# A change to a kernel

A Trainium2 kernel in raw Bass. Each change is traced through the code before it is run; then its result is given, and at the end why.

## The inputs

From the reference program:

~~~python
D_MODEL = 1024
BATCH = 1
SEQ = 512
DEPTH = 2
DEC_BATCH = 8
DEC_SEQ = 1
PAST_LEN = 1024
PAGE_SIZE = 128
N_EVEN = (DEPTH + 1) // 2
N_ODD = DEPTH // 2
A_WIDTH = D_MODEL // 2
DH_A = 128
H_A = A_WIDTH // DH_A
DK_B = 128
DV_B = 128
H_B = (D_MODEL // 2) // DK_B
PROJ_SPLITS = (A_WIDTH, 2 * A_WIDTH, 3 * A_WIDTH, 3 * A_WIDTH + H_B * DK_B,
               3 * A_WIDTH + 2 * H_B * DK_B, 3 * A_WIDTH + 2 * H_B * DK_B + H_B * DV_B)
N_PROJ = 3 * A_WIDTH + 2 * H_B * DK_B + 2 * H_B * DV_B
DILATED = ((128, 1), (512, 4), (2048, 16))
W_MAX = 2048
Q_BLOCK = 128
NUM_BUCKETS = 32
MAX_DISTANCE = 2048
HGRN_CHUNK = 64
POOL_WINDOWS = (2, 4, 8, 16)
POOL_GROUP = D_MODEL // 4
POOL_KEEP = 15
N_GROUPS = 4
EXPERTS_PER_GROUP = 8
N_EXPERTS = 32
TOP_K = 2
D_EXPERT = 512
MOE_BLOCK = 128
MOE_BLOCK_SMALL = 8
EPS = 1e-6
kernel_name = 'hybrid_dilated_hgrn2_pool_hmoe_step'
_drawn_inputs = setup_inputs
def setup_inputs(seed: int = 0) -> dict:
    key = jax.random.key(seed)
    ks = jax.random.split(key, 23)
    f32 = jnp.float32
    l_buf = min(W_MAX, PAST_LEN)
    def nrm(k, shape, scale):
        return jax.random.normal(k, shape, f32) * scale
    return {
        'x_prompt': nrm(ks[0], (BATCH, SEQ, D_MODEL), 1.0),
        'x_sample': nrm(ks[1], (DEC_BATCH, DEC_SEQ, D_MODEL), 1.0),
        'cache_win_k': nrm(ks[2], (N_EVEN, DEC_BATCH, l_buf, H_A, DH_A), 1.0),
        'cache_win_v': nrm(ks[3], (N_EVEN, DEC_BATCH, l_buf, H_A, DH_A), 1.0),
        'state_hgrn': nrm(ks[4], (N_EVEN, DEC_BATCH, H_B, DK_B, DV_B), 0.3),
        'state_pool': nrm(ks[5], (N_ODD, DEC_BATCH, POOL_KEEP, D_MODEL), 1.0),
        'rel_bias': nrm(ks[6], (NUM_BUCKETS, H_A), 0.5),
        'norm_mix': 1.0 + nrm(ks[7], (DEPTH, D_MODEL), 0.05),
        'norm_ffn': 1.0 + nrm(ks[8], (DEPTH, D_MODEL), 0.05),
        'norm_final': 1.0 + nrm(ks[9], (D_MODEL,), 0.05),
        'w_in': nrm(ks[10], (N_EVEN, D_MODEL, N_PROJ), D_MODEL ** -0.5),
        'w_out': nrm(ks[11], (N_EVEN, A_WIDTH + H_B * DV_B, D_MODEL), (A_WIDTH + H_B * DV_B) ** -0.5),
        'hgrn_lb': nrm(ks[12], (N_EVEN + 1, H_B * DK_B), 0.5),
        'hgrn_gnorm': 1.0 + nrm(ks[13], (N_EVEN, DV_B), 0.05),
        'pool_w': nrm(ks[14], (N_ODD, len(POOL_WINDOWS), POOL_GROUP, POOL_GROUP), POOL_GROUP ** -0.5),
        'pool_scale': 1.0 + nrm(ks[15], (N_ODD, D_MODEL), 0.05),
        'moe_wg_group': nrm(ks[16], (DEPTH, D_MODEL, N_GROUPS), D_MODEL ** -0.5),
        'moe_bg_group': nrm(ks[17], (DEPTH, N_GROUPS), 0.01),
        'moe_wg_exp': nrm(ks[18], (DEPTH, D_MODEL, N_EXPERTS), D_MODEL ** -0.5),
        'moe_bg_exp': nrm(ks[19], (DEPTH, N_EXPERTS), 0.01),
        'moe_w1': nrm(ks[20], (DEPTH, N_EXPERTS, D_MODEL, D_EXPERT), D_MODEL ** -0.5),
        'moe_w3': nrm(ks[21], (DEPTH, N_EXPERTS, D_MODEL, D_EXPERT), D_MODEL ** -0.5),
        'moe_w2': nrm(ks[22], (DEPTH, N_EXPERTS, D_EXPERT, D_MODEL), D_EXPERT ** -0.5),
    }
def setup_inputs(seed=0):
    import zlib
    import numpy as np
    out = dict(_drawn_inputs(seed))
    spreads = {}
    factors = {'moe_bg_group': 3.428, 'moe_bg_exp': 2.817}
    for name, (base, spread) in spreads.items():
        noise = np.random.default_rng([zlib.crc32(name.encode()), seed]).standard_normal(out[name].shape)
        drawn = base * np.exp(spread * noise) if base else spread * noise
        out[name] = __import__('jax').numpy.asarray(drawn.astype(out[name].dtype))
    for name, factor in factors.items():
        out[name] = (out[name] * factor).astype(out[name].dtype)
    return out
~~~

## The kernel

This version passes the check below. Parts that the changes do not touch are left out, as marked.

~~~python
from contextlib import ExitStack
import numpy as np
import concourse.bass as bass
from concourse import mybir
ALU = mybir.AluOpType
ACT = mybir.ActivationFunctionType
F32 = mybir.dt.float32
I32 = mybir.dt.int32
U32 = mybir.dt.uint32
AX = mybir.AxisListType
P = 128
D = 1024
KC = D // P
SEQ = 512
NT = SEQ // P
NB = 8
TILES = NT + 1
TOK = SEQ + NB
HEADS = 4
DH = 128
AW = HEADS * DH
NPROJ = 7 * AW
PAST = 1024
NG = 4
EPG = 8
NE = 32
FE = 512
FC = FE // P
CAP = 64
NOV = 2 * TOK // (CAP + 1)
SLOTS = (NE + NOV) * CAP
THR = (TOK + CAP - 1) // CAP
EPS = 1e-6
SCALE = DH ** -0.5
PIECE = 4096
RING = 6
NEG = -1e30
BRANCHES = ((128, 1), (512, 4), (2048, 16))
BUCKETS = 32
MAXD = 2048
WINDOWS = (2, 4, 8, 16)
KEEP = 15
LEVELS = (128, 64, 32, 16)
ROWW = 640
NDEC = 257
def rows_of(t):
    return P if t < NT else NB
def shape_constants():
    def bucket(d):
        big = 16 + np.floor(np.log(np.maximum(d, 1) / 16) / np.log(MAXD / 16) * 16).astype(np.int32)
        return np.where(d < 16, d, np.minimum(big, BUCKETS - 1))
    def columns(dist):
        dist = np.asarray(dist)
        ok = dist >= 0
        d = np.where(ok, dist, 0)
        mult = sum(((d % s == 0) & (d <= w) & ok).astype(np.int32) for w, s in BRANCHES)
        out = np.zeros((BUCKETS + 1, len(d)), np.float32)
        out[bucket(d), np.arange(len(d))] = mult > 0
        out[BUCKETS] = np.where(mult > 0, np.log(np.maximum(mult, 1)), NEG)
        return out
    prompt = columns(SEQ - 1 - np.arange(ROWW))
    p = np.arange(P)
    near = P - p
# ... lines 64 to 71 left out
    reset = np.broadcast_to((np.arange(SEQ) % P != 0).astype(np.float32), (P, SEQ))
    one = lambda a: np.broadcast_to(np.asarray(a, np.float32), (P, len(a)))
    valid = np.stack([(p < rows_of(k)) for k in range(TILES)], 1)
    square = np.concatenate([np.eye(P), np.ones((P, P)), s < t], 1)
    small = np.concatenate([one(np.arange(NE)), one(np.arange(NE) * CAP), one((np.arange(THR) + 1) * CAP), valid,
                            np.ones((P, NE))], 1)
    masks = np.concatenate(levels + [reset], 1)
    pool = np.zeros((P, 3, len(WINDOWS), P), np.float32)
    for g, w in enumerate(WINDOWS):
        own = ((s <= t) & (t - s < w)).astype(np.float32)
        before = (P + t - s < w).astype(np.float32)
        pool[:, 0, g] = own / np.minimum(w, t + 1) - np.eye(P)
        pool[:, 1, g] = own / w - np.eye(P)
        pool[:, 2, g] = before / w
    state = np.zeros((P, 2, len(WINDOWS), NB), np.float32)
    for g, w in enumerate(WINDOWS):
        for b in range(NB):
            state[b * KEEP + KEEP - (w - 1):(b + 1) * KEEP, 0, g, b] = 1 / w
            state[b, 1, g, b] = 1 / w - 1
    pools = np.concatenate([pool.reshape(P, -1), state.reshape(P, -1)], 1)
    return {k: np.ascontiguousarray(v, dtype=np.float32) for k, v in
            (("c_onehot", onehot), ("c_square", square), ("c_small", small), ("c_masks", masks), ("c_pool", pools))}
def build(nc, a, outs, consts):
    (y_prompt, y_sample, k_prompt, v_prompt, s_prompt, p_prompt, k_sample, v_sample, s_sample, p_sample) = outs
    slot_x = nc.dram_tensor("slot_x", (SLOTS, D), F32, kind="Internal").ap()
    slot_y = nc.dram_tensor("slot_y", (SLOTS, D), F32, kind="Internal").ap()
    bias_rows = nc.dram_tensor("bias_rows", (HEADS, P, ROWW), F32, kind="Internal").ap()
    with ExitStack() as ctx:
        ring = ctx.enter_context(nc.sbuf_tensor("ring", [P, RING, PIECE], F32))
        ARENA = 28600
        arena = ctx.enter_context(nc.sbuf_tensor("arena", [P, ARENA], F32))
        ps = ctx.enter_context(nc.psum_tensor("ps", [P, 8, 512], F32))
        def sem(name):
            return ctx.enter_context(nc.semaphore(name))
        def at(lo, *shape):
            n = int(np.prod(shape))
            assert lo + n <= ARENA, (lo, shape)
            v = arena[:, lo:lo + n]
            if len(shape) == 1:
                return v
            names = "abcd"[:len(shape)]
            return v.rearrange(f"p ({' '.join(names)}) -> p {' '.join(names)}",
                               **{k: s for k, s in zip(names, shape)})
        def wide(ap, shape, axis):
            return ap.unsqueeze(axis).broadcast_to(shape)
        hT = at(0, KC, TOK)
        catT = at(0, KC, TOK)
        qT = at(4160, HEADS, TOK)
        kT = at(6240, HEADS, TOK)
        vtok = at(8320, TILES, AW)
        qbT = at(10880, HEADS, TOK)
        fT = at(12960, HEADS, TOK)
        ib = at(15040, TILES, AW)
        gb = at(17600, TILES, AW)
        xin = [at(20160 + 1024 * i, D) for i in range(2)]
        hrow = at(22208, D)
        gain0 = at(23232, D)
        junk = at(24256, D)
        toep = at(20160, HEADS, SEQ)
        prob = [at(22208 + 512 * i, SEQ) for i in range(2)]
        probT = [at(23232 + 512 * i, NT, P) for i in range(2)]
        ktok = [at(24256 + 512 * i, AW) for i in range(2)]
        relx = at(25280, HEADS)
        relrep = at(25288, NB, HEADS)
        onehot = at(25320, ROWW + NDEC)
        brow = at(26220, ROWW)
        astat = at(26862, 96)
        keyT = [at(20160 + 1024 * i, 2 * HEADS, P) for i in range(2)]
        dscT = at(22208, 2, NB, HEADS)
        dlog = at(22272, NDEC)
# ... lines 142 to 157 left out
        smask = [at(24000 + 512 * i, 4, P) for i in range(2)]
        state = at(25024, HEADS, DH)
        sq = at(25536, HEADS, DH)
        gnb = at(26048, DH)
        ostage = at(26176, HEADS, DH)
        hstat = at(26688, 160)
        vonly = at(22208, AW)
        tmp_kv = at(22720, HEADS, DH)
        osq = at(23232, 32)
        osT = at(23264, HEADS, NB)
        gsT = at(23296, HEADS, NB)
        gncol = at(23328, 1)
        sstat = at(23332, 128)
        masks = at(26970, 4, P)
        reset = at(27482, SEQ)
        x = at(4160, TILES, D)
        hall = at(9280, TILES, D)
        xg = at(9280, D)
        yst = at(10304, D)
        gat = [at(9280 + 1024 * i, D) for i in range(4)]
        htile = at(14400, KC, P)
        wr = at(15424, 2, KC, NG + NE)
        rbias = at(16000, 2, NG + NE)
        xgT = at(16072, KC, 2 * CAP)
        sg = at(17096, FE)
        hact = at(17608, FE)
        hactT = at(26900, FC, 2 * CAP)
        gain = [at(18120 + 1024 * i, D) for i in range(2)]
        R = 20168
        lg = at(R, TILES, NG + NE)
        g8 = at(R + 180, TILES, 8)
# ... lines 189 to 205 left out
        dbase = at(R + 1669, NE)
        ovf = at(R + 1701, NOV)
        cmp = at(R + 1725, NE, THR)
        assert THR * NE <= 320 and NOV <= 24
        poolc = at(22216, 3, len(WINDOWS), P)
        poolstate = at(22216 + 1536, 2, len(WINDOWS), NB)
# ... lines 212 to 215 left out
        spare = at(26900, D)
        ecmp = at(2048, NOV, NE)
        C = 28000
        ident = at(C, P)
# ... lines 220 to 226 left out
        ones32 = small[:, 2 * NE + THR + TILES:]
        M = C + 384 + 3 * NE + THR + TILES
        ssq = at(M, TILES)
        rms = at(M + 5, TILES)
        gates = at(M + 10, TILES, 2)
        slotu = at(M + 20, TILES, 2).bitcast(U32)
        slotf = at(M + 30, TILES, 2)
        tables = [at(lo, NOV + 1).bitcast(I32) for lo in (M + 40, M + 85)]
        lbl = at(M + 65, 2, HEADS)
        lb = at(M + 73, HEADS)
        oml = at(M + 77, HEADS)
        lbs = at(M + 81, HEADS)
        assert M + 85 + NOV + 1 <= ARENA and NOV + 1 <= 25
        consts_in = sem("consts_in")
        masks_in = sem("masks_in")
        x_in = [sem(f"x_in{i}") for i in range(2)]
        gain_in = sem("gain_in")
        meansq = sem("meansq")
        root = sem("root")
        h_ready = sem("h_ready")
        h_turned = sem("h_turned")
        hT_ready = sem("hT_ready")
        w_in = [sem(f"w_in{i}") for i in range(7)]
        kv_in = [sem(f"kv_in{i}") for i in range(4)]
        kv_used = sem("kv_used")
        state_in = sem("state_in")
        wout_in = [sem(f"wout_in{i}") for i in range(2)]
        unit_done = sem("unit_done")
        unit_out = sem("unit_out")
        kt_turned = sem("kt_turned")
        ktok_ready = sem("ktok_ready")
# ... lines 258 to 261 left out
        brow_done = sem("brow_done")
        brow_ready = sem("brow_ready")
        brow_stored = sem("brow_stored")
        toep_in = sem("toep_in")
        logit_done = sem("logit_done")
        logit_ready = sem("logit_ready")
# ... lines 268 to 288 left out
        vs_stored = sem("vs_stored")
        zeros_ready = sem("zeros_ready")
        slots_cleared = sem("slots_cleared")
        lb_in = sem("lb_in")
        lb_exp = sem("lb_exp")
# ... lines 294 to 349 left out
        y_final = sem("y_final")
        wt_in = [sem(f"wt_in{i}") for i in range(RING)]
        w1_used = sem("w1_used")
        xg_in = sem("xg_in")
# ... lines 354 to 363 left out
        PAIRS = NE // 2
# ... lines 365 to 368 left out
        TURNED, COLUMNS, PRODUCTS, SILU, GATED, ACT_TURNED, ACT_COLUMNS, ROWS, OUT = range(1, 10)
        def over_count(j, step):
            return 9 * j + step
        FIRST = 14
        UNITS = [4, 8, 13, 17, 21, 26, 31]
        def piece_slot(half, j):
            return (FIRST + 2 * j + half) % RING
        w1v = ring[:, :, :].rearrange("p s (k f) -> p s k f", k=KC)
        w2v = ring[:, :, :].rearrange("p s (k d) -> p s k d", k=FC)
        kvv = ring[:, :, :].rearrange("p s (b w t c) -> p s b w t c", b=2, w=2, t=2)
        stv = ring[:, 11 % RING, :].rearrange("p (b h v) -> p b h v", b=NB, h=HEADS)
        xp = a["x_prompt"].rearrange("b (t p) d -> p (b t) d", p=P)
        xs = a["x_sample"].rearrange("b t d -> (b t) d")
        def x_rows(t):
            return xp[:, t, :] if t < NT else xs
        def gate_rows(name, layer, e):
            return a[name][layer, bass.ds(e, 1), :, :].rearrange("a (k p) f -> p (a k) f", p=P)
        def slot_rows(tensor, block):
            return tensor[bass.ds(block * CAP, CAP), :]
        def chained(eng, signal):
            n = [0]
            def link(instruction):
                n[0] += 1
                instruction.then_inc(signal, 1)
                eng.wait_ge(signal, n[0])
            return link
        block = ctx.enter_context(nc.Block())
        @block.sync
        def _(sp):
            for t in range(TILES):
                if t >= 2:
                    sp.wait_ge(h_ready, t - 1)
                sp.dma_start(xin[t % 2][0:rows_of(t)], x_rows(t)).then_inc(x_in[t % 2], 16)
                if t == 1:
                    for c in range(RING):
                        sp.dma_start(w1v[:, c], a["w_in"][0, :, c * AW:(c + 1) * AW].rearrange(
                            "(k p) f -> p k f", p=P)).then_inc(w_in[c], 16)
            sp.wait_ge(unit_done, UNITS[1 - 1])
            sp.dma_start(w1v[:, 0], a["w_in"][0, :, 6 * AW:7 * AW].rearrange(
                "(k p) f -> p k f", p=P)).then_inc(w_in[6], 16)
            for c in range(4):
                sp.wait_ge(unit_done, UNITS[c + 1])
                for b in range(2):
                    for w, name in enumerate(("cache_win_k", "cache_win_v")):
                        src = a[name][0, 2 * c + b].rearrange("r h d -> r (h d)")
                        dst = kvv[:, (7 + c) % RING, b, w]
                        for to, of in ((dst[:, 0, :], src[PAST - P:PAST, :]),
                                       (dst[0:96, 1, :], src[512:893:4, :]),
                                       (dst[96:P, 1, :], src[0:497:16, :])):
                            sp.dma_start(to, of).then_inc(kv_in[c], 16)
            sp.wait_ge(unit_done, UNITS[6 - 1])
            sp.dma_start(stv[:, :, :, :], a["state_hgrn"][0].rearrange("b h k v -> k b h v")).then_inc(state_in, 16)
            for c in range(2):
                if c == 0:
                    sp.wait_ge(unit_done, UNITS[7 - 1])
                else:
                    sp.wait_ge(kv_used, 1)
                sp.dma_start(w1v[:, (12 + c) % RING], a["w_out"][0, :, c * 512:(c + 1) * 512].rearrange(
                    "(k p) f -> p k f", p=P)).then_inc(wout_in[c], 16)
            def load(l, e, half, j, before):
                if before is not None:
                    sp.wait_ge((w1_used, h_done, y_done)[j], before)
                s = piece_slot(half, j)
                name = ("moe_w1", "moe_w3", "moe_w2")[j]
                sp.dma_start(w2v[:, s] if j == 2 else w1v[:, s], gate_rows(name, l, e)).then_inc(wt_in[s], 16)
            for l in range(2):
                for j in range(3):
# ... lines 436 to 446 left out
                sp.wait_ge(slots_ready, l + 1)
                n_over = sp.value_load(tables[l][0:1, NOV:NOV + 1], min_val=0, max_val=NOV)
                with sp.If(n_over > 0):
                    sp.wait_ge(y_done, PAIRS * (l + 1))
                    with sp.Fori(0, NOV) as j:
                        with sp.If(n_over > j):
                            e = sp.value_load(tables[l][0:1, bass.ds(j, 1)], min_val=0, max_val=NE - 1)
                            for k, name in enumerate(("moe_w1", "moe_w3", "moe_w2")):
                                s = piece_slot(0, k)
                                dst = w2v[:, s] if k == 2 else w1v[:, s]
                                sp.dma_start(dst, gate_rows(name, l, e)).then_inc(over_in[l], 16)
                            sp.wait_ge(over_step[l], over_count(j, ROWS))
                            sp.sem_inc(over_seen, 1)
                        with sp.Else():
                            sp.nop()
                    sp.nop()
                with sp.Else():
                    sp.nop()
                sp.nop()
        @block.gpsimd
        def _(pool):
            zero = gb[:, 0:2, :].rearrange("p a b -> p (a b)")
            nc.gpsimd.memset(zero, 0.0).then_inc(zeros_ready, 1)
            for l in range(2):
                pool.wait_ge(slots_ready, l + 1)
                if l == 0:
                    pool.wait_ge(slots_cleared, 32)
                for t in range(TILES):
                    for k in range(2):
                        n = rows_of(t)
                        pool.indirect_dma_start(
                            out=slot_x[:, :], out_offset=bass.IndirectOffsetOnAxis(ap=slotu[0:n, t, k:k + 1], axis=0),
                            in_=hall[0:n, t, :], in_offset=None).then_inc(scattered, 16)
                pool.wait_ge(y_all_stored[l], 1)
                for t in range(TILES):
                    for k in range(2):
                        n = rows_of(t)
                        g = TILES * l + t
                        if t >= 2:
                            pool.wait_ge(gat_used, g - 1)
                        pool.indirect_dma_start(
                            out=gat[2 * (t % 2) + k][0:n, :], out_offset=None, in_=slot_y[:, :],
                            in_offset=bass.IndirectOffsetOnAxis(ap=slotu[0:n, t, k:k + 1], axis=0),
                        ).then_inc(gathered[t % 2], 16)
        @block.scalar
        def _(act):
            link = chained(act, act_chain)
            act.dma_start(gain0, a["norm_mix"][0:1, :].partition_broadcast(P).rearrange("p a d -> p (a d)")).then_inc(gain_in, 16)
            act.dma_start(at(C, 384), consts["c_square"]).then_inc(consts_in, 16)
            act.dma_start(small, consts["c_small"]).then_inc(consts_in, 16)
            with nc.allow_non_contiguous_dma(reason="1024 words of the gates' lower bound, once"):
                for j in range(2):
                    act.dma_start(lbl[:, j, :], a["hgrn_lb"][j].rearrange("(h k) -> k h", k=P)).then_inc(lb_in, 16)
            act.dma_start(at(26970, 4 * P + SEQ), consts["c_masks"]).then_inc(masks_in, 16)
            act.dma_start(onehot[0:BUCKETS + 1], consts["c_onehot"]).then_inc(rel_in, 16)
            act.dma_start(relx[0:BUCKETS, :], a["rel_bias"]).then_inc(rel_in, 16)
            act.wait_ge(zeros_ready, 1)
            act.dma_start(slot_x.rearrange("(p j) d -> p j d", p=P),
                          wide(gb[:, 0:2, :].rearrange("p a b -> p (a b)"), [P, SLOTS // P, D], 1)).then_inc(slots_cleared, 16)
            act.dma_start(slot_y[NE * CAP:SLOTS, :].rearrange("(p j) d -> p j d", p=P),
                          wide(gb[:, 0:2, :].rearrange("p a b -> p (a b)"), [P, NOV * CAP // P, D], 1)).then_inc(slots_cleared, 16)
            def roots(t, m):
                act.wait_ge(meansq, m + 1)
                nc.scalar.activation(rms[0:rows_of(t), t:t + 1], ssq[0:rows_of(t), t:t + 1], ACT.Sqrt).then_inc(root, 1)
            for t in range(TILES):
                n = rows_of(t)
                roots(t, t)
                act.wait_ge(h_turned, t + 1)
                b = 2 * (t % 2)
                nc.scalar.activation(hT[:, :, t * P:t * P + n],
                                     ps[:, b:b + 2, :].rearrange("p b (k c) -> p (b k) c", k=4)[:, :, 0:n],
                                     ACT.Copy).then_inc(hT_ready, 1)
            unit = 0
            for c in range(7):
                if c in (0, 1, 3, 4):
                    dst = {0: qT, 1: kT, 3: qbT, 4: fT}[c]
                    fn = {0: ACT.Copy, 1: ACT.Copy, 3: ACT.Silu, 4: ACT.Sigmoid}[c]
                    for h in range(HEADS):
                        act.wait_ge(unit_done, unit + 1)
                        nc.scalar.activation(dst[:, h, 0:SEQ], ps[:, unit % 2, :], fn)
                        nc.scalar.activation(dst[:, h, SEQ:TOK], ps[:, 2 + unit % 2, 0:NB], fn).then_inc(unit_out, 1)
                        unit += 1
                else:
                    dst = {2: vtok, 5: ib, 6: gb}[c]
                    fn = ACT.Silu if c == 6 else ACT.Copy
                    if c == 6:
                        act.wait_ge(slots_cleared, 32)
                    for t in range(TILES):
                        n = rows_of(t)
                        act.wait_ge(unit_done, unit + 1)
                        nc.scalar.activation(dst[0:n, t, :], ps[0:n, unit % 2, :], fn).then_inc(unit_out, 1)
                        unit += 1
                if c == 2:
                    act.wait_ge(unit_out, unit)
                    act.dma_start(v_prompt.rearrange("a b (t p) h d -> p (a b t) (h d)", p=P), vtok[:, 0:NT, :]).then_inc(stored, 16)
                    act.dma_start(v_sample.rearrange("a b t h d -> (a b t) (h d)"), vtok[0:NB, NT, :]).then_inc(vs_stored, 16)
            for t in range(TILES):
                n = rows_of(t)
                act.wait_ge(kt_turned, t + 1)
                if t >= 2:
                    act.wait_ge(ktok_stored[t % 2], 16 * (t // 2))
                nc.scalar.activation(ktok[t % 2][0:n, :], ps[0:n, 4 + t % 2, :], ACT.Copy).then_inc(ktok_ready, 1)
                act.wait_ge(ktok_ready, t + 1)
                dst = (k_prompt.rearrange("a b (t p) h d -> p (a b t) (h d)", p=P)[:, t, :] if t < NT
                       else k_sample.rearrange("a b t h d -> (a b t) (h d)"))
                act.dma_start(dst, ktok[t % 2][0:n, :]).then_inc(ktok_stored[t % 2], 16)
            act.wait_ge(brow_ready, 1)
            act.dma_start(bias_rows, wide(brow[0:HEADS], [HEADS, P, ROWW], 1)).then_inc(brow_stored, 16)
            act.wait_ge(brow_stored, 16)
            act.dma_start(toep, bass.AP(bias_rows.tensor, P - 1, [[ROWW - 1, P], [P * ROWW, HEADS], [1, SEQ]])).then_inc(toep_in, 16)
            for n in range(HEADS * NT):
                i = n % NT
                w = (i + 1) * P
                act.wait_ge(logit_ready, n + 1)
                nc.scalar.activation(prob[n % 2][:, 0:w], prob[n % 2][:, 0:w], ACT.Exp,
                                     bias=astat[:, n:n + 1], accum_out=astat[:, 16 + n:17 + n]).then_inc(prob_ready, 1)
                act.wait_ge(prob_turned, n + 1)
                nc.scalar.activation(probT[n % 2][:, 0:i + 1, :],
                                     ps[:, 2 + n % 2, 0:w].rearrange("p (a b) -> p a b", b=P), ACT.Copy).then_inc(probT_ready, 1)
            for b in range(NB):
                act.wait_ge(key_turned, b + 1)
                if b == 0:
                    act.wait_ge(att_out, HEADS * NT)
                p2 = 2 * (b % 2)
                nc.scalar.activation(keyT[b % 2][:, :, :],
# ... lines 572 to 626 left out
            for t in range(TILES):
                act.dma_start(x[0:rows_of(t), t, :], x_rows(t)).then_inc(xres_in, 16)
            act.dma_start(gain[1], a["norm_ffn"][0:1, :].partition_broadcast(P).rearrange("p a d -> p (a d)")).then_inc(router_in, 16)
            for l in range(2):
# ... lines 631 to 633 left out
                act.dma_start(rbias[:, l, NG:], a["moe_bg_exp"][l:l + 1, :].partition_broadcast(P).rearrange("p a d -> p (a d)")).then_inc(router_in, 16)
            act.dma_start(at(22216, 1536 + 64), consts["c_pool"]).then_inc(pool_in, 16)
            act.dma_start(prev[0:NB * KEEP], a["state_pool"][0].rearrange("b r d -> (b r) d")).then_inc(pool_in, 16)
            act.dma_start(pscale, a["pool_scale"].partition_broadcast(P).rearrange("p a d -> p (a d)")).then_inc(pool_in, 16)
            act.dma_start(gain[0], a["norm_mix"][1:2, :].partition_broadcast(P).rearrange("p a d -> p (a d)")).then_inc(pool_in, 16)
            def experts(l):
                for t in range(TILES):
                    m = TILES * (1 if l == 0 else 3) + t
                    g = TILES * l + t
                    roots(t, m)
                    n = rows_of(t)
                    act.wait_ge(hn_turned, g + 1)
                    if g:
# ... lines 647 to 653 left out
                def load_rows(i):
                    act.dma_start(xg, slot_x[bass.ds(i * 2 * CAP, 2 * CAP), :]).then_inc(xg_in, 16)
                def pair(i, first, last):
                    if not last:
                        act.wait_ge(x_turned, PAIRS * l + i + 1)
                        load_rows(i + 1)
                    act.wait_ge(h_done, PAIRS * l + i + 1)
                    nc.scalar.activation(sg, ps[:, 2, :], ACT.Silu).then_inc(silu_ready, 1)
                    act.wait_ge(y_done, PAIRS * l + i + 1)
                    if not first:
                        act.wait_ge(y_stored, 16 * PAIRS * l + 16 * i)
                    nc.scalar.activation(yst, ps[:, 5:7, :].rearrange("p a b -> p (a b)"), ACT.Copy).then_inc(y_out, 1)
                    act.wait_ge(y_out, PAIRS * l + i + 1)
                    act.dma_start(slot_y[bass.ds(i * 2 * CAP, 2 * CAP), :], yst).then_inc(y_stored, 16)
                act.wait_ge(scattered, 16 * 2 * TILES * (l + 1))
                load_rows(0)
# ... lines 670 to 673 left out
                act.wait_ge(y_stored, 16 * PAIRS * (l + 1))
                n_over = act.value_load(tables[l][0:1, NOV:NOV + 1], min_val=0, max_val=NOV)
                with act.If(n_over > 0):
                    with act.Fori(0, NOV) as j:
                        with act.If(n_over > j):
                            act.dma_start(xg[0:CAP, :], slot_rows(slot_x, NE + j)).then_inc(over_in[l], 16)
                            act.wait_ge(over_step[l], over_count(j, PRODUCTS))
                            nc.scalar.activation(sg[0:CAP], ps[0:CAP, 2, :], ACT.Silu).then_inc(over_step[l], 1)
                            act.wait_ge(over_step[l], over_count(j, ROWS))
                            nc.scalar.activation(yst[0:CAP, :], ps[0:CAP, 5:7, :].rearrange("p a b -> p (a b)"),
                                                 ACT.Copy).then_inc(over_step[l], 1)
                            act.wait_ge(over_step[l], over_count(j, OUT))
                            act.dma_start(slot_rows(slot_y, NE + j), yst[0:CAP, :]).then_inc(over_stored[l], 16)
                            act.wait_ge(over_stored[l], 16 * j + 16)
                            act.sem_inc(over_seen, 1)
# ... lines 689 to 701 left out
            for t in range(TILES):
                n = rows_of(t)
                act.wait_ge(mix_done, t + 1)
                if t:
# ... lines 706 to 719 left out
            for t in range(TILES):
# ... lines 721 to 723 left out
                dst = y_prompt.rearrange("b (t p) d -> p (b t) d", p=P)[:, t, :] if t < NT else y_sample.rearrange("b t d -> (b t) d")
                act.dma_start(dst, x[0:rows_of(t), t, :]).then_inc(stored, 16)
            act.wait_ge(stored, 16 * (3 + TILES))
            act.wait_ge(vs_stored, 16)
# ... lines 728 to 732 left out
        def _(dve):
            link = chained(dve, dve_chain)
            V = nc.vector
            def norm(x_of, h_of, gain_of, count, before=None, after=None):
                def squares(t):
                    n = rows_of(t)
                    if before:
                        before(t)
                    link(V.tensor_tensor_reduce(junk_of[0][0:n], x_of(t), x_of(t), 1.0, 0.0, ALU.mult, ALU.add,
                                                ssq[0:n, t:t + 1]))
                    V.tensor_scalar(ssq[0:n, t:t + 1], ssq[0:n, t:t + 1], 1.0 / D, EPS, ALU.mult, ALU.add).then_inc(meansq, 1)
                def scaled(t):
                    n = rows_of(t)
                    dve.wait_ge(root, count + t + 1)
                    link(V.reciprocal(rms[0:n, t:t + 1], rms[0:n, t:t + 1]))
                    if after:
                        after(t)
                    return V.scalar_tensor_tensor(h_of(t), x_of(t), rms[0:n, t:t + 1], gain_of[0:n], ALU.mult, ALU.mult)
                return squares, scaled
            junk_of = [junk]
            squares, scaled = norm(
                lambda t: xin[t % 2][0:rows_of(t)], lambda t: hrow[0:rows_of(t)], gain0, 0,
                before=lambda t: dve.wait_ge(x_in[t % 2], 16 * (t // 2 + 1)),
                after=lambda t: dve.wait_ge(h_turned, t) if t else dve.wait_ge(gain_in, 16))
            squares(0)
            for t in range(TILES):
                if t + 1 < TILES:
                    if t + 1 < TILES:
                        squares(t + 1)
                scaled(t).then_inc(h_ready, 1)
            dve.wait_ge(rel_in, 32)
            V.memset(relx[BUCKETS:BUCKETS + 1, :], 1.0).then_inc(rel_ready, 1)
            dve.wait_ge(rel_ready, 1)
            V.tensor_copy(relrep[0:BUCKETS + 1], wide(relx[0:BUCKETS + 1, :], [BUCKETS + 1, NB, HEADS], 1)).then_inc(rel_ready, 1)
            dve.wait_ge(brow_done, 1)
            V.tensor_copy(brow[0:HEADS], ps[0:HEADS, 6:8, :].rearrange("p a b -> p (a b)")[:, 0:ROWW]).then_inc(brow_ready, 1)
            dve.wait_ge(lb_in, 32)
            link(V.tensor_tensor(lbs, lbl[:, 0, :], lbl[:, 1, :], ALU.max))
            V.tensor_tensor(lbl, lbl, wide(lbs, [P, 2, HEADS], 1), ALU.subtract).then_inc(lbl_ready, 1)
            def logits(n):
                h, i = n // NT, n % NT
                w = (i + 1) * P
                dve.wait_ge(logit_done, n + 1)
                if n >= 2:
                    dve.wait_ge(prob_turned, n - 1)
                if n == 0:
                    dve.wait_ge(toep_in, 16)
                link(V.scalar_tensor_tensor(prob[n % 2][:, 0:w], ps[:, n % 2, 0:w], SCALE, toep[:, h, SEQ - w:SEQ], ALU.mult, ALU.add))
                V.tensor_reduce(astat[:, n:n + 1], prob[n % 2][:, 0:w], AX.X, ALU.max, negate=True).then_inc(logit_ready, 1)
            def normed(n):
                w = (n % NT + 1) * P
                dve.wait_ge(prob_ready, n + 1)
                link(V.reciprocal(astat[:, 32 + n:33 + n], astat[:, 16 + n:17 + n]))
                V.tensor_scalar(prob[n % 2][:, 0:w], prob[n % 2][:, 0:w], astat[:, 32 + n:33 + n], None, ALU.mult).then_inc(prob_normed, 1)
            def out_heads(n):
                h, i = n // NT, n % NT
                dve.wait_ge(att_done, n + 1)
                V.tensor_copy(catT[:, h, i * P:(i + 1) * P], ps[:, 4 + n % 2, 0:P]).then_inc(att_out, 1)
# ... lines 791 to 820 left out
            dve.wait_ge(att_out, HEADS * NT + 1)
            dve.wait_ge(masks_in, 16)
            def blocks(ap, n):
                return ap.rearrange("p (b n) -> p b n", n=n)
# ... lines 825 to 834 left out
                def differ(n, at_):
                    V.tensor_tensor(blocks(ldif, n), blocks(lcum, n),
                                    blocks(lcum, n)[:, :, at_:at_ + 1].broadcast_to([P, SEQ // n, n]), ALU.subtract).then_inc(dif_ready, 1)
                def exped(step):
                    dve.wait_ge(exp_ready, 6 * h + step + 1)
# ... lines 840 to 878 left out
            for t in range(NT):
# ... lines 880 to 887 left out
                o_ = ib[:, t, :].rearrange("p (h v) -> p h v", h=HEADS)
                link(V.tensor_tensor(ostage, o_, wide(r_, [P, HEADS, DH], 2), ALU.mult))
                link(V.tensor_tensor(ostage, ostage, wide(gnb, [P, HEADS, DH], 1), ALU.mult))
                V.tensor_tensor(ostage.rearrange("p h v -> p (h v)"), ostage.rearrange("p h v -> p (h v)"), gb[:, t, :],
                                ALU.mult).then_inc(og_ready, 1)
            dve.wait_ge(state_in, 16)
# ... lines 894 to 926 left out
            for t in range(TILES):
                n = rows_of(t)
                dve.wait_ge(wo_done, 2 * (t + 1))
                if t == 0:
# ... lines 931 to 933 left out
            def experts(l):
                squares, scaled = norm(lambda t: x[0:rows_of(t), t, :], lambda t: hall[0:rows_of(t), t, :], gain[1],
                                       TILES * (1 if l == 0 else 3))
                junk_of[0] = spare
# ... lines 938 to 945 left out
                def logit(t):
                    n = rows_of(t)
                    dve.wait_ge(rlog_done, TILES * l + t + 1)
                    link(V.tensor_tensor(lg[0:n, t, :], ps[0:n, 4 + t % 2, 0:NG + NE], rbias[0:n, l, :], ALU.add))
# ... lines 950 to 962 left out
                link(V.tensor_copy(gsel.unsqueeze(2), gi8[:, :, 0:1]))
                link(V.tensor_tensor(g4, wide(iota[:, 0:NG], [P, TILES, NG], 1), wide(gsel, [P, TILES, NG], 2), ALU.is_equal))
                for t in range(TILES):
                    link(V.tensor_tensor(sel[:, t], lg[:, t, NG:].rearrange("p (g e) -> p g e", g=NG),
                                         wide(g4[:, t, :], [P, NG, EPG], 2), ALU.mult))
                for t in range(TILES):
                    link(V.tensor_reduce(e8[:, t, :], sel[:, t].rearrange("p g e -> p e g"), AX.X, ALU.add))
# ... lines 970 to 974 left out
                link(V.tensor_copy(eid, ei8[:, :, 0:2]))
                link(V.scalar_tensor_tensor(eid, wide(gsel, [P, TILES, 2], 2), float(EPG), eid, ALU.mult, ALU.add))
                for t in range(TILES):
                    link(V.tensor_tensor(oh[:, t], wide(iota, [P, 2, NE], 1), wide(eid[:, t, :], [P, 2, NE], 2), ALU.is_equal))
                link(V.tensor_tensor(mem, oh[:, :, 0, :], oh[:, :, 1, :], ALU.add))
                V.tensor_tensor(mem, mem, wide(valid, [P, TILES, NE], 2), ALU.mult).then_inc(mem_ready, 1)
                dve.wait_ge(gexp_ready, l + 1)
                link(V.tensor_reduce(gden, dexp[:, :, 0:NG], AX.X, ALU.add))
# ... lines 983 to 989 left out
                count = ps[:, 7, 0:NE]
                link(V.tensor_tensor(cmp, wide(count, [P, NE, THR], 2), wide(thr, [P, NE, THR], 1), ALU.is_gt))
                link(V.tensor_reduce(novx, cmp, AX.X, ALU.add))
                link(V.tensor_tensor_scan(ovend, ones32, novx, 0.0, ALU.mult, ALU.add))
                link(V.tensor_tensor(dbase, ovend, novx, ALU.subtract))
                link(V.tensor_scalar(dbase, dbase, float(CAP), float((NE - 1) * CAP), ALU.mult, ALU.add))
                link(V.tensor_tensor(dbase, dbase, ebase, ALU.subtract))
                link(V.tensor_scalar(over, rank, float(CAP), None, ALU.is_ge))
# ... lines 998 to 1007 left out
                link(V.tensor_copy(tables[l][:, 0:NOV], ovf))
                V.tensor_copy(tables[l][:, NOV:NOV + 1], ovend[:, NE - 1:NE]).then_inc(slots_ready, 1)
                def gated(i, first):
                    dve.wait_ge(silu_ready, PAIRS * l + i + 1)
                    if not first:
                        dve.wait_ge(hact_turned, PAIRS * l + i)
                    V.tensor_tensor(hact, sg, ps[:, 3, :], ALU.mult).then_inc(hact_ready, 1)
                    dve.wait_ge(hact_turned, PAIRS * l + i + 1)
                    if not first:
                        dve.wait_ge(y_done, PAIRS * l + i)
                    V.tensor_copy(hactT.rearrange("p k c -> p (k c)"), ps[:, 4, :]).then_inc(hactT_ready, 1)
                def columns(i, first):
                    dve.wait_ge(x_turned, PAIRS * l + i + 1)
                    if not first:
                        dve.wait_ge(h_done, PAIRS * l + i)
                    V.tensor_copy(xgT.rearrange("p k c -> p (k c)"), ps[:, 0:2, :].rearrange("p a b -> p (a b)")).then_inc(xT_ready, 1)
# ... lines 1024 to 1031 left out
                with dve.If(n_over > 0):
                    with dve.Fori(0, NOV) as j:
                        with dve.If(n_over > j):
                            dve.wait_ge(over_step[l], over_count(j, TURNED))
                            V.tensor_copy(xgT[:, :, 0:CAP], ps[:, 0, :].rearrange("p (k c) -> p k c", k=KC)).then_inc(over_step[l], 1)
                            dve.wait_ge(over_step[l], over_count(j, SILU))
                            V.tensor_tensor(hact[0:CAP], sg[0:CAP], ps[0:CAP, 3, :], ALU.mult).then_inc(over_step[l], 1)
                            dve.wait_ge(over_step[l], over_count(j, ACT_TURNED))
                            V.tensor_copy(hactT[:, :, 0:CAP], ps[:, 4, 0:FC * CAP].rearrange("p (k c) -> p k c", k=FC)).then_inc(over_step[l], 1)
                        with dve.Else():
                            dve.nop()
# ... lines 1043 to 1077 left out
        def _(pe):
            T = nc.tensor
            pe.wait_ge(consts_in, 32)
            for t in range(TILES):
                n = rows_of(t)
                pe.wait_ge(h_ready, t + 1)
                if t >= 2:
                    pe.wait_ge(hT_ready, t - 1)
# ... lines 1086 to 1094 left out
            for c in range(7):
                slot = c % RING
                pe.wait_ge(w_in[c], 16)
                for m in range(HEADS if c in (0, 1, 3, 4) else TILES):
                    if unit >= 2:
                        pe.wait_ge(unit_out, unit - 1)
                    for k in range(KC):
# ... lines 1102 to 1105 left out
                        else:
                            n = rows_of(m)
                            last = T.matmul(ps[0:n, unit % 2, :], hT[:, k, m * P:m * P + n], w1v[:, slot, k, :],
                                            start=(k == 0), stop=(k == KC - 1))
                    last.then_inc(unit_done, 1)
                    unit += 1
            units = unit
# ... lines 1113 to 1122 left out
            def scores(n):
                h, i = n // NT, n % NT
                if n >= 2:
                    pe.wait_ge(logit_ready, n - 1)
                T.matmul(ps[:, n % 2, 0:(i + 1) * P], qT[:, h, i * P:(i + 1) * P], kT[:, h, 0:(i + 1) * P],
                         start=True, stop=True).then_inc(logit_done, 1)
# ... lines 1129 to 1149 left out
            def key_scores(b):
                pe.wait_ge(keyT_ready, b + 1)
                for t in range(2):
                    for h in range(HEADS):
                        c = t * 32 + b * HEADS + h
                        last = T.matmul(ps[:, 4, c:c + 1], keyT[b % 2][:, HEADS * t + h, :], qT[:, h, SEQ + b:SEQ + b + 1],
                                        start=True, stop=True)
                last.then_inc(dscore_done if b == NB - 1 else dscore_part, 1)
# ... lines 1158 to 1254 left out
            def products(j, halves):
                for k in range(KC):
                    for half in halves:
                        r_ = slice(half * CAP, (half + 1) * CAP)
                        last = T.matmul(ps[r_, 2 + j, :], xgT[:, k, r_], w1v[:, piece_slot(half, j), k, :],
                                        start=(k == 0), stop=(k == KC - 1))
                return last
            def results(halves):
                for c in range(2):
                    for k in range(FC):
                        for half in halves:
                            r_ = slice(half * CAP, (half + 1) * CAP)
                            last = T.matmul(ps[r_, 5 + c, :], hactT[:, k, r_], w2v[:, piece_slot(half, 2), k, c * 512:(c + 1) * 512],
                                            start=(k == 0), stop=(k == FC - 1))
                return last
# ... lines 1270 to 1295 left out
                def turn(i, first):
                    pe.wait_ge(xg_in, 16 * PAIRS * l + 16 * i + 16)
                    if not first:
                        pe.wait_ge(xT_ready, PAIRS * l + i)
                    for k in range(KC):
                        last = T.transpose(ps[:, k // 4, (k % 4) * P:(k % 4 + 1) * P], xg[:, k * P:(k + 1) * P], ident)
                    last.then_inc(x_turned, 1)
# ... lines 1303 to 1384 left out
_INS = ["x_prompt", "x_sample", "cache_win_k", "cache_win_v", "state_hgrn", "state_pool", "rel_bias", "norm_mix",
        "norm_ffn", "norm_final", "w_in", "w_out", "hgrn_lb", "hgrn_gnorm", "pool_w", "pool_scale", "moe_wg_group",
        "moe_bg_group", "moe_wg_exp", "moe_bg_exp", "moe_w1", "moe_w3", "moe_w2"]
_OUTS = [(1, SEQ, D), (NB, 1, D), (1, 1, SEQ, HEADS, DH), (1, 1, SEQ, HEADS, DH), (1, 1, HEADS, DH, DH), (1, 1, KEEP, D),
         (1, NB, 1, HEADS, DH), (1, NB, 1, HEADS, DH), (1, NB, HEADS, DH, DH), (1, NB, 1, D)]
def kernel(**inputs):
# ... lines 1391 to 1395 left out
    arrays, a, consts = {}, {}, {}
    for name in _INS:
        v = _np.ascontiguousarray(inputs[name])
        arrays[f"in_{name}"] = v
        a[name] = nc.dram_tensor(f"in_{name}", v.shape, _mybir.dt.from_np(v.dtype), kind="ExternalInput").ap()
    for name, v in shape_constants().items():
        arrays[name] = v
        consts[name] = nc.dram_tensor(name, v.shape, _mybir.dt.from_np(v.dtype), kind="ExternalInput").ap()
    outs = [nc.dram_tensor(f"out_{i}", s, _mybir.dt.float32, kind="ExternalOutput").ap() for i, s in enumerate(_OUTS)]
# ... lines 1405 to 1408 left out
~~~

## The check

Each version is built for the chip and then run in the instruction-level simulator with its race detector on. The run must end, and the outputs must be finite and agree with the reference within bounds. A version can fail by a data race, a semaphore race, a deadlock, NaN or inf, wrong values, a read of memory that it has not written, or a refusal by the build. The simulator fills memory that was never written with NaN and refuses most reads of bytes that still belong to an earlier tile.

## Change 1, to the kernel above

~~~diff
--- before.py
+++ after.py
@@ -123,7 +123,7 @@
         fT = at(12960, HEADS, TOK)
         ib = at(15040, TILES, AW)
         gb = at(17600, TILES, AW)
-        xin = [at(20160 + 1024 * i, D) for i in range(2)]
+        xin = [at(4160 + 1024 * t, D) for t in range(TILES)]
         hrow = at(22208, D)
         gain0 = at(23232, D)
         junk = at(24256, D)
@@ -170,6 +170,7 @@
         sstat = at(23332, 128)
         masks = at(26970, 4, P)
         reset = at(27482, SEQ)
+        zero = at(26970, D)
         x = at(4160, TILES, D)
         hall = at(9280, TILES, D)
         xg = at(9280, D)
@@ -239,7 +240,7 @@
         assert M + 85 + NOV + 1 <= ARENA and NOV + 1 <= 25
         consts_in = sem("consts_in")
         masks_in = sem("masks_in")
-        x_in = [sem(f"x_in{i}") for i in range(2)]
+        x_in = [sem(f"x_in{i}") for i in range(TILES)]
         gain_in = sem("gain_in")
         meansq = sem("meansq")
         root = sem("root")
@@ -396,13 +397,10 @@
         @block.sync
         def _(sp):
             for t in range(TILES):
-                if t >= 2:
-                    sp.wait_ge(h_ready, t - 1)
-                sp.dma_start(xin[t % 2][0:rows_of(t)], x_rows(t)).then_inc(x_in[t % 2], 16)
-                if t == 1:
-                    for c in range(RING):
-                        sp.dma_start(w1v[:, c], a["w_in"][0, :, c * AW:(c + 1) * AW].rearrange(
-                            "(k p) f -> p k f", p=P)).then_inc(w_in[c], 16)
+                sp.dma_start(xin[t][0:rows_of(t)], x_rows(t)).then_inc(x_in[t], 16)
+            for c in range(RING):
+                sp.dma_start(w1v[:, c], a["w_in"][0, :, c * AW:(c + 1) * AW].rearrange(
+                    "(k p) f -> p k f", p=P)).then_inc(w_in[c], 16)
             sp.wait_ge(unit_done, UNITS[1 - 1])
             sp.dma_start(w1v[:, 0], a["w_in"][0, :, 6 * AW:7 * AW].rearrange(
                 "(k p) f -> p k f", p=P)).then_inc(w_in[6], 16)
@@ -465,12 +463,19 @@
                 sp.nop()
         @block.gpsimd
         def _(pool):
-            zero = gb[:, 0:2, :].rearrange("p a b -> p (a b)")
             nc.gpsimd.memset(zero, 0.0).then_inc(zeros_ready, 1)
+            pool.wait_ge(brow_ready, 1)
+            pool.dma_start(bias_rows, wide(brow[0:HEADS], [HEADS, P, ROWW], 1)).then_inc(brow_stored, 16)
+            pool.wait_ge(brow_stored, 16)
+            pool.dma_start(toep, bass.AP(bias_rows.tensor, P - 1, [[ROWW - 1, P], [P * ROWW, HEADS], [1, SEQ]])).then_inc(toep_in, 16)
+            pool.wait_ge(unit_done, UNITS[1])
+            for table, lo in ((slot_x, 0), (slot_y, NE * CAP)):
+                rows = table[lo:SLOTS, :].rearrange("(p j) d -> p j d", p=P)
+                pool.dma_start(rows, wide(zero, [P, rows.shape[1], D], 1)).then_inc(slots_cleared, 16)
+            pool.wait_ge(slots_cleared, 32)
+            pool.dma_start(at(26970, 4 * P + SEQ), consts["c_masks"]).then_inc(masks_in, 16)
             for l in range(2):
                 pool.wait_ge(slots_ready, l + 1)
-                if l == 0:
-                    pool.wait_ge(slots_cleared, 32)
                 for t in range(TILES):
                     for k in range(2):
                         n = rows_of(t)
@@ -497,14 +502,8 @@
             with nc.allow_non_contiguous_dma(reason="1024 words of the gates' lower bound, once"):
                 for j in range(2):
                     act.dma_start(lbl[:, j, :], a["hgrn_lb"][j].rearrange("(h k) -> k h", k=P)).then_inc(lb_in, 16)
-            act.dma_start(at(26970, 4 * P + SEQ), consts["c_masks"]).then_inc(masks_in, 16)
             act.dma_start(onehot[0:BUCKETS + 1], consts["c_onehot"]).then_inc(rel_in, 16)
             act.dma_start(relx[0:BUCKETS, :], a["rel_bias"]).then_inc(rel_in, 16)
-            act.wait_ge(zeros_ready, 1)
-            act.dma_start(slot_x.rearrange("(p j) d -> p j d", p=P),
-                          wide(gb[:, 0:2, :].rearrange("p a b -> p (a b)"), [P, SLOTS // P, D], 1)).then_inc(slots_cleared, 16)
-            act.dma_start(slot_y[NE * CAP:SLOTS, :].rearrange("(p j) d -> p j d", p=P),
-                          wide(gb[:, 0:2, :].rearrange("p a b -> p (a b)"), [P, NOV * CAP // P, D], 1)).then_inc(slots_cleared, 16)
             def roots(t, m):
                 act.wait_ge(meansq, m + 1)
                 nc.scalar.activation(rms[0:rows_of(t), t:t + 1], ssq[0:rows_of(t), t:t + 1], ACT.Sqrt).then_inc(root, 1)
@@ -529,8 +528,6 @@
                 else:
                     dst = {2: vtok, 5: ib, 6: gb}[c]
                     fn = ACT.Silu if c == 6 else ACT.Copy
-                    if c == 6:
-                        act.wait_ge(slots_cleared, 32)
                     for t in range(TILES):
                         n = rows_of(t)
                         act.wait_ge(unit_done, unit + 1)
@@ -550,10 +547,6 @@
                 dst = (k_prompt.rearrange("a b (t p) h d -> p (a b t) (h d)", p=P)[:, t, :] if t < NT
                        else k_sample.rearrange("a b t h d -> (a b t) (h d)"))
                 act.dma_start(dst, ktok[t % 2][0:n, :]).then_inc(ktok_stored[t % 2], 16)
-            act.wait_ge(brow_ready, 1)
-            act.dma_start(bias_rows, wide(brow[0:HEADS], [HEADS, P, ROWW], 1)).then_inc(brow_stored, 16)
-            act.wait_ge(brow_stored, 16)
-            act.dma_start(toep, bass.AP(bias_rows.tensor, P - 1, [[ROWW - 1, P], [P * ROWW, HEADS], [1, SEQ]])).then_inc(toep_in, 16)
             for n in range(HEADS * NT):
                 i = n % NT
                 w = (i + 1) * P
@@ -751,8 +744,8 @@
                 return squares, scaled
             junk_of = [junk]
             squares, scaled = norm(
-                lambda t: xin[t % 2][0:rows_of(t)], lambda t: hrow[0:rows_of(t)], gain0, 0,
-                before=lambda t: dve.wait_ge(x_in[t % 2], 16 * (t // 2 + 1)),
+                lambda t: xin[t][0:rows_of(t)], lambda t: hrow[0:rows_of(t)], gain0, 0,
+                before=lambda t: dve.wait_ge(x_in[t], 16),
                 after=lambda t: dve.wait_ge(h_turned, t) if t else dve.wait_ge(gain_in, 16))
             squares(0)
             for t in range(TILES):
~~~

### Trace

1. The hunks in order.
 - `xin` becomes five tiles `at(4160 + 1024 * t, D)`, covering words 4160 to 9280.
 - `zero = at(26970, D)` is a new name over `masks` and `reset`.
 - `x_in` becomes five semaphores.
 - The SP loop drops its `h_ready` waits and issues five x loads, then six weight loads.
 - The Pool block keeps the memset, now into the new `zero`. It also takes the `bias_rows` and `toep` DMAs, the clearing of `slot_x` and `slot_y`, and the `c_masks` load.
 - ACT loses the mask load, `act.wait_ge(zeros_ready, 1)`, the two clearing DMAs, the `slots_cleared` wait before `gb`, and the `bias_rows`/`toep` DMAs.
 - DVE reads `xin[t]` and waits `x_in[t]` at 16.

2. Do the new `xin` tiles collide with early users of 4160 to 9280? `hT` is 8 × 520 = 4160 words, so it ends at 4160. `qT` covers 4160 to 6240, `kT` 6240 to 8320, and `vtok` starts at 8320. `xin[4]` covers 8256 to 9280.
 The first `qT` write follows `act.wait_ge(unit_done, unit + 1)`. Before it, ACT has gone through `act.wait_ge(h_turned, t + 1)` for t = 0 to 4. PE turns tile 4 only after `pe.wait_ge(h_ready, t + 1)` = 5, and DVE's `scaled(4).then_inc(h_ready, 1)` is its last read of `xin`. All `qT`, `kT` and `vtok` writes are therefore behind all reads of `xin`.

3. Are the loads still matched by their waits? For t = 0, 2 and 4, `x_in[t]` receives exactly 16 and `before` waits for 16. No buffer is reused, so dropping `sp.wait_ge(h_ready, t - 1)` exposes no overwrite. For t = 4 the load fills 8 rows and DVE reads rows 0 to 7. The weight loads go to ring slots 0 to 5 with one semaphore each, as before.

4. Does `zero` fit? 26970 + 1024 = 27994, below `C` = 28000. `astat` ends at 26862 + 96 = 26958. The printed names starting at 26900 (`hactT`, `spare`) belong to the expert phase. Lines 142 to 157 are left out and are not guessed at.

5. The `bias_rows` path on Pool: `pool.wait_ge(brow_ready, 1)` precedes the store, and DVE's `tensor_copy(brow...)` carries that increment. `pool.wait_ge(brow_stored, 16)` separates the DRAM write from the skewed read. DVE at n = 0 waits `toep_in` at 16. `toep` covers 20160 to 22208, which the printed early code no longer uses since `xin` left. `hrow` starts at 22208, so it is untouched. This path is ordered.

6. Operands of the clearing DMAs: `NOV` = 1040 // 65 = 16 and `SLOTS` = 48 × 64 = 3072. `slot_x` gives 24 rows per partition; `slot_y` from row 2048 gives 1024 / 128 = 8. The sources are `zero` broadcast to [128, 24, 1024] and [128, 8, 1024]. A repeated source is allowed, since the Trainium skill's DMA page only objects to a destination naming an element twice. The shapes agree.

7. Who writes `zero`, and what orders the clearing read behind that write? The writer is `nc.gpsimd.memset(zero, 0.0).then_inc(zeros_ready, 1)`. The readers are the two `pool.dma_start(rows, wide(zero, ...))` calls. The old reader was behind `act.wait_ge(zeros_ready, 1)`, which the diff removes. The Pool block is printed whole and waits on `brow_ready`, `brow_stored` and `unit_done`, but never on `zeros_ready`.

8. Can one of those three waits carry the memset's completion indirectly? `brow_ready` comes from DVE after `rel_in` and `brow_done`. `brow_stored` is the completion of Pool's own DMA reading `brow`. `unit_done` at `UNITS[1]` = 8 comes from PE matmuls fed by `hT` and the weights. In the printed code the removed ACT line was the only wait on `zeros_ready`, so none of these producers now depends on the memset. No chain leads from `zeros_ready` to the DMA.

9. Does same-queue program order close it? The Trainium skill's GPSIMD page states that completion gates whatever waits on an instruction's semaphore and does not hold back the next Pool instruction, and that the eight cores run on independently. Each core fills 16 partitions, while a pair of cores generates the descriptors. The data is then read by SDMA engines, not by the core that wrote it. Issue order therefore leaves the memset's write and the DMA's read unordered.
 The kernel itself shows the needed form on another engine: ACT writes `ktok`, then does `act.wait_ge(ktok_ready, t + 1)` before its own DMA reads it. `y_out` before the `yst` store is the same. The suspicion stands: 26970 to 27994 is written and read with no edge between. In time the memset will usually have finished long before unit 8, so the values would likely be right, but the ordering is absent.

10. The mask load over `zero`: `pool.wait_ge(slots_cleared, 32)` requires both DMAs in full, so their reads are done before `c_masks` lands. DVE waits `masks_in` at 16 before its mask work. Against the memset this write is ordered only through the clearing DMAs, which themselves have no edge to it, so the same gap recurs.

11. The remaining places: `gb` no longer holds zeros, so losing `act.wait_ge(slots_cleared, 32)` before it is harmless. The scatter into `slot_x` follows Pool's own wait for 32. Later overflow stores into `slot_y` follow `scattered` and so the clearing. For deadlock: Pool needs `brow_ready` and then `unit_done` 8, and neither needs Pool's masks or clearing. DVE needs `toep_in`, which needs only `brow_ready`. No cycle appears.

12. Weighing: allocation, semaphores, shapes and the other moved transfers hold. The one fault is the unwaited memset before the clearing DMA on the Pool queue. It is present on every schedule as a missing edge, even where timing hides it from the values. The forecast is that the race detector reports the write of `zero` against its DMA read, the first such pair being the `slot_x` clearing.

Verdict before the run: it fails with a data race (chance of passing: 17 in 100).

### Result

The version failed with a data race.

~~~text
RaceCondition: Single-core race (core 0)
READ(arena) without proper synchronization with prior op WRITE(arena) which is Pool instruction #5, but this READ is only synchronized with Pool instructions through #4. The current op is SDMA packets on SWDGE queue 0 (qPoolDynamic) engines 0,1,2,3,4,5,6,7,8,9,10,11,12,13,14,15 (#2 on engine 0).
Prior Instruction I-332 :  PL Memset out=[dt.float32@arena_set+26970:[[28600, 128], [1, 1024]]] mode=Const constant=0  update:S[zeros_ready]++1
Current Instruction I-338 :  PL DMACopy wait:S[unit_done]>=8 out=[dt.float32@slot_x_set:[[1024, 3072], [1, 1], [1, 1024]]] in=[dt.float32@arena_set+26970:[[28600, 128], [0, 24], [1, 1024]]] queue=qPoolDynamic mode=Copy oob_is_err=True cce_op=AluOpType.bypass single_packet=False ant_dge_precooked=False  update:S[slots_cleared]+=16
~~~

## Trying a fix

Step 7 of the trace already found this: Pool instruction #5, `nc.gpsimd.memset(zero, 0.0)`, writes arena words from 26970, and the `slot_x` clearing DMA reads them behind `unit_done` >= 8 only. The repair tried here supplies a Pool wait for `zeros_ready` at 1 before the clearing loop.

~~~diff
--- before.py
+++ after.py
@@ -469,4 +469,5 @@
             pool.wait_ge(brow_stored, 16)
             pool.dma_start(toep, bass.AP(bias_rows.tensor, P - 1, [[ROWW - 1, P], [P * ROWW, HEADS], [1, SEQ]])).then_inc(toep_in, 16)
+            pool.wait_ge(zeros_ready, 1)
             pool.wait_ge(unit_done, UNITS[1])
             for table, lo in ((slot_x, 0), (slot_y, NE * CAP)):
~~~

The memset carries the increment to `zeros_ready`, so a wait for 1 puts both clearing reads, and through `slots_cleared` the `c_masks` write, behind it. No deadlock can arise, since the memset waits for nothing. The risk is a second fault hidden by the first: the left-out lines 142 to 157 may hold early names over 26970 to 27994, or a left-out line may rely on ACT having passed the old waits. Chance of passing: 82 in 100.

The patched version passed the check.

The run confirms that the added wait for `zeros_ready` orders the clears and that no second fault shows in the simulator; the patched version was not run on a chip. It cures the fault and gives up no part of the change. The cause's "behind `unit_done` >= 8 only" is too narrow: Pool had also passed `brow_ready` and `brow_stored`. A place just after the `unit_done` wait would serve as well.

## Why change 1 failed

Before the change, the clears read `gb` behind ACT's wait on `zeros_ready`. Stale words would reach `slot_x` or `slot_y` only if the memset were still running after unit 8, which is unlikely.

The trace in hindsight. The forecast before the first run was right, and by the real cause. Steps 7 to 9 decided it, and the message confirms the pair that step 12 named. The gap that step 10 saw for the `c_masks` load closes with the same added wait. The pass of the patched version also agrees with steps 2 to 6 and 11 in the simulator; steps 4, 5 and 8 had lines 142 to 157 and other omitted parts unseen.

To carry over. When a DMA moves to the engine that fills its source, check that it still stands behind a wait, directly or through a chain, or an explicit drain, that covers the fill's completion: on Pool, the race detector does not take queue order as putting a memset's completion before a later DMA's read.
